# A change to a kernel

A Trainium2 kernel in Tile. Each change is traced through the code before it is run; then its result is given, and at the end why.

## The inputs

From the reference program:

~~~python
D_MODEL = 1024
BATCH = 1
SEQ = 2048
DEPTH = 1
RET_HEADS = 4
RET_DK = 64
RET_DV = 128
RET_CHUNK = 128
RET_ROPE_BASE = 10000.0
SWA_HEADS = 8
SWA_KV_HEADS = 2
SWA_HEAD_DIM = 64
SWA_GROUP = SWA_HEADS // SWA_KV_HEADS
WINDOW = 128
SWA_BLOCK = WINDOW
NUM_BUCKETS = 32
MAX_DISTANCE = 128
RET_QK = RET_HEADS * RET_DK
RET_V = RET_HEADS * RET_DV
SWA_Q = SWA_HEADS * SWA_HEAD_DIM
SWA_KV = SWA_KV_HEADS * SWA_HEAD_DIM
D_MIX = RET_V + SWA_Q
SPLIT_SIZES = (RET_QK, RET_QK, RET_V, RET_V, SWA_Q, SWA_KV, SWA_KV, SWA_Q)
D_IN = sum(SPLIT_SIZES)
NORM_EPS = 1e-6
GN_EPS = 1e-5
NEG_INF = -1e30
kernel_name = "hybrid_retention_swa_sink_layer"
_drawn_inputs = setup_inputs
def setup_inputs(seed: int = 0) -> dict:
    key = jax.random.key(seed)
    ks = jax.random.split(key, 9)
    f32 = jnp.float32
    x = jax.random.normal(ks[0], (BATCH, SEQ, D_MODEL), f32)
    norm_w = 1.0 + 0.02 * jax.random.normal(ks[1], (D_MODEL,), f32)
    w_in = jax.random.normal(ks[2], (D_MODEL, D_IN), f32) * D_MODEL ** -0.5
    ret_norm_w = 1.0 + 0.02 * jax.random.normal(ks[3], (RET_V,), f32)
    q_norm_w = 1.0 + 0.02 * jax.random.normal(ks[4], (SWA_HEAD_DIM,), f32)
    k_norm_w = 1.0 + 0.02 * jax.random.normal(ks[5], (SWA_HEAD_DIM,), f32)
    sinks = 0.5 * jax.random.normal(ks[6], (SWA_HEADS,), f32)
    rel_bias = 0.1 * jax.random.normal(ks[7], (NUM_BUCKETS, SWA_HEADS), f32)
    w_out = jax.random.normal(ks[8], (D_MIX, D_MODEL), f32) * D_MIX ** -0.5
    return {"x": x, "norm_w": norm_w, "w_in": w_in, "ret_norm_w": ret_norm_w,
            "q_norm_w": q_norm_w, "k_norm_w": k_norm_w, "sinks": sinks,
            "rel_bias": rel_bias, "w_out": w_out}
def setup_inputs(seed=0):
    import zlib
    import numpy as np
    out = dict(_drawn_inputs(seed))
    spreads = {}
    factors = {'norm_w': 3.249,
     'ret_norm_w': 7.665,
     'q_norm_w': 8.0,
     'k_norm_w': 8.0,
     'sinks': 8.0,
     'rel_bias': 8.0}
    for name, (base, spread) in spreads.items():
        noise = np.random.default_rng([zlib.crc32(name.encode()), seed]).standard_normal(out[name].shape)
        drawn = base * np.exp(spread * noise) if base else spread * noise
        out[name] = __import__('jax').numpy.asarray(drawn.astype(out[name].dtype))
    for name, factor in factors.items():
        out[name] = (out[name] * factor).astype(out[name].dtype)
    return out
~~~

## The kernel

This version passes the check below. Parts that the changes do not touch are left out, as marked.

~~~python
import bisect
import itertools
import numpy as np
import concourse.bass as bass
import concourse.tile as tile
from concourse import mybir
from concourse._compat import with_exitstack
from concourse.masks import make_identity
F32 = mybir.dt.float32
F32R = mybir.dt.float32r
I32 = mybir.dt.int32
AF = mybir.ActivationFunctionType
ALU = mybir.AluOpType
PSUM = bass.MemoryType.PSUM
DRAM = bass.MemoryType.DRAM
S, D = 2048, 1024
P = 128
NCH = S // P
NP = NCH // 2
KT = D // P
RH, RDK, RDV = 4, 64, 128
AH, KVH, HD = 8, 2, 64
GRP = AH // KVH
NEG = -1e30
NORM_EPS = 1e-6
GN_EPS = 1e-5
RSQRT_MAGIC = 1597463007.0
# ... lines 28 to 35 stand in the diff
class Turns:
    def __init__(self, many):
        groups = [range(p, min(p + many, NP)) for p in range(0, NP, many)]
        self.all = [(m, p) for step in STEPS for group in groups for m in step for p in group]
        self.at = {mp: i for i, mp in enumerate(self.all)}
        self.first = {m: min(self.at[m, p] for p in range(NP)) for m in range(1, 8)}
FOURS, THREES, TWOS = Turns(4), Turns(3), Turns(2)
OPENING = 4
# ... lines 44 to 50 stand in the diff
    def __init__(self, tag=None, shape=None, dtype=F32, name="", share=None, ap=None):
        self.tag, self.shape, self.dtype, self.name, self.share = tag, shape, dtype, name, share
        self.ap, self.left, self.end = ap, 0, 0.0
        self.writer, self.readers = None, []
    def __call__(self):
        return self.ap
class Part(Buf):
    def __init__(self, whole, of):
        super().__init__()
        self.whole, self.of = whole, of
    def __call__(self):
        return self.of(self.whole())
class Op:
    __slots__ = ("cost", "go", "bufs", "new", "due", "after", "left", "ready", "n", "end", "seen", "set", "label", "by")
class Program:
    def __init__(self, alloc, engines):
        self.ops, self.alloc, self.engines = [], alloc, engines
    def op(self, cost, go, r=(), w=(), due=0.0, table=None, label="", also=()):
        o = Op()
        o.cost, o.go, o.due, o.after, o.set, o.label = cost, go, due, [], table, label
        o.n, o.left, o.ready, o.end, o.seen, o.by = len(self.ops), 0, 0.0, 0.0, 0.0, None
        deps = set()
        for b in r:
            if b.writer is not None:
                deps.add(b.writer)
        for b in w:
            if b.writer is not None:
                deps.add(b.writer)
            deps.update(b.readers)
        for b in r:
            b.readers.append(o)
        for b in w:
            b.writer, b.readers = o, []
        o.bufs = list(dict.fromkeys((*r, *w, *also)))
        for b in o.bufs:
            b.left += 1
        o.new = [b for b in (*w, *also) if b.ap is None and b.tag]
        for d in deps:
            if d is not o:
                d.after.append(o)
                o.left += 1
        self.ops.append(o)
        return o
    def emit(self):
# ... lines 95 to 109 left out
        while done < count:
            best = None
            for e, found in avail.items():
                top = None
                base = free[e]
                for due, n, o in found[:48]:
                    if top is not None and top[0] <= base + 1e-9 and not e == "T":
                        break
                    occ, lat, shared = o.cost[e]
# ... lines 119 to 162 left out
            (s, _, _, o, wait), e = best
            occ, lat, shared = o.cost[e]
# ... lines 165 to 209 left out
            for d in o.after:
                d.left -= 1
                same = len(d.cost) == 1 and e in d.cost and e in ("T", "A", "Q") and not o.label.startswith("load")
# ... lines 213 to 225 left out
def dve(n, two=False, lat=0.08):
    return (0.067 + n / 960, 0.067 + n / 960 + lat, two)
def act(n, more=0.0):
    return (0.094 + n / 1200 + more, 0.2 + n / 1200 + more, False)
def pool(n, two=True):
    return (0.05 + n * (2.34e-3 if two else 1.08e-3), 0.13 + n * (2.34e-3 if two else 1.08e-3), True)
def both(n):
    return {"V": dve(n, True)}
def small(n=1):
    return {"V": (0.2 * n, 0.28 * n, True)}
# ... lines 236 to 238 left out
def f32(n, count):
    t = count * (n / 600 + 0.01)
    return {"T": (t, t + 0.25, False)}
def turns(count):
    t = 0.109 * count
    return {"T": (t, t + 0.25, False)}
def dma(kb, issue=0.45):
    return {"Q": (kb / 310, 2.6, issue)}
class Order:
    def __init__(self, tc):
        self.tc, self.last = tc, None
    def put(self, ins):
        if self.last is not None:
            self.tc.add_manual_dep(
                ins.ins,
                self.last.ins.name,
                mybir.DependencyInfo(mybir.DependencyClass.NoSync, mybir.DependencyReason.DATA),
                reason="order of the program",
# ... lines 257 to 262 stand in the diff
    def __getattr__(self, name):
        op = getattr(self.engine, name)
        return lambda *a, **k: self.order.put(op(*a, **k))
@with_exitstack
def layer(ctx, tc, xt, xfirst, xtok, nw, w_in, w_rn, qkw, sinks, biasg, rope, dmask, gpow, w_out, out):
    nc = tc.nc
    order = Order(tc)
    V, G, A, Q, T = (Engine(order, e) for e in (nc.vector, nc.gpsimd, nc.scalar, nc.sync, nc.tensor))
    const = ctx.enter_context(tc.tile_pool(name="const", bufs=1))
    sbuf = ctx.enter_context(tc.tile_pool(name="pool", bufs=1))
    little = ctx.enter_context(tc.tile_pool(name="small", bufs=SMALL))
    psum = ctx.enter_context(tc.tile_pool(name="psum", bufs=1, space=PSUM))
    dram = ctx.enter_context(tc.tile_pool(name="dram", bufs=1, space=DRAM))
    def alloc(b):
        if b.tag == "bank":
# ... lines 278 to 281 left out
        return little.tile(b.shape, F32, tag=b.tag, bufs=COUNTS.get(b.tag, SMALL), name=b.name)
    prog = Program(alloc, {"V": V, "G": G, "A": A, "Q": Q, "T": T})
    op = prog.op
    def kb(name, share, dtype=F32):
        return Buf("k", None, dtype, name, share)
    def hb(name):
        return Buf("h", None, F32, name)
    def sb(name, shape):
        return Buf(name, shape, F32, name)
    def ps(share="rest", name="m"):
        return Buf("bank", None, F32, name, share)
# ... lines 293 to 297 left out
    def given(ap):
        return Buf(ap=ap)
    BESIDE = {"A": (0.4, 3.5, False)}
    def load(b, src, due, kbytes=256, to=lambda t: t, cost=None, also=(), of=lambda t: t):
        op(
            cost or dma(kbytes), lambda e: e.dma_start(to(b()), of(src())), [src], [b], due, label=f"load {b.name}",
            also=also,
        )
    def store(dst, b, due, kbytes=256, of=lambda t: t):
# ... lines 307 to 309 left out
    ident = fixed([P, P], "ident")
    nw_sb = fixed([P, KT], "nw_sb")
    wr = fixed([P, 4], "wr")
# ... lines 313 to 326 left out
    akv_rows = dram.tile([(NCH + 1) * P, 512], F32, name="aq1_dram")
    akv_dram = {c: Buf(name="aq1_dram", ap=akv_rows[(c + 1) * P : (c + 2) * P, :]) for c in range(-1, NCH)}
# ... lines 329 to 333 left out
    def rsqrt(eng, y, x, n, due, yb, xb, tag, cost=None):
# ... lines 335 to 343 left out
        for _ in range(3):
# ... lines 345 to 359 left out
    def split(raw, n, due, share, name, scale=None):
# ... lines 361 to 386 left out
    def combine(a, b, alu, n, due, place=None, share=None, name="", scale=None):
# ... lines 388 to 403 left out
    def weights(src, c0, n, scale, base, seq):
        W = {m: [None] * 4 for m in range(1, 8)}
        at = {m: base + seq.first[m] for m in W}
        col, cols = scale
        def raw(q, i, due):
# ... lines 409 to 414 left out
        def by(k):
            return (col, k) if k < cols else None
        def part(m, i, t, scale=None):
            W[m][i] = split(t, n, at[m] - 1.5 + 0.1 * i, "wh", "w", scale)
# ... lines 419 to 450 left out
    def blocks(src, base, seq, keep):
        B, held = {}, {}
# ... lines 453 to 472 left out
    def kept_blocks(base, seq):
        B = {}
        of = {
            1: lambda p: x_in(2 * p, 0), 2: lambda p: x_in(2 * p, 1), 4: lambda p: x_in(2 * p + 1, 1),
            5: lambda p: s_dram[0][p], 6: lambda p: s_dram[1][p], 7: lambda p: s_dram[2][p], 3: lambda p: s_dram[3][p],
        }
# ... lines 479 to 490 left out
    def opening():
        made = []
        for k in range(KT // 2):
            t, hi, lo = kb("x", "raw"), kb("x", "x", F32R), kb("x", "x", F32R)
            load(t, given(xfirst[k]), -4.95 + 0.1 * k)
            parts = []
# ... lines 497 to 511 left out
    turn = Buf(name="turn", ap=())
    def products(B, W, n, base, seq, sink, plus=None, opening=None):
        s, u, t, bank = {}, {}, {}, {}
        def passes(m, acc, xh, xl, cols, k, d, goes_on, parts, which):
            wh, wl = W[m][k]
            def go(e):
                for i in which:
                    a, b = ((xh, wh), (xh, wl), (xl, wh))[i]
                    e.matmul(
                        acc()[:, :n], a()[:, cols], b()[:, :n], start=(not goes_on and k == i == 0),
                        stop=(k == 3 and i == 2), skip_group_check=goes_on,
                    )
            pairs = ((parts[0], wh), (parts[0], wl), (parts[1], wh))
            reads = list(dict.fromkeys(b for i in which for b in pairs[i]))
            op(f32r(n, len(which)), go, reads, [acc, turn], d, label=f"product {m}", also=(xh, xl, wh, wl))
        for m, p in seq.all:
# ... lines 528 to 533 left out
                bank[p] = ps("first" if opening else "block", "acc")
            acc = bank[p]
# ... lines 536 to 551 left out
            def add(dst, a, acc=acc, due=d - 3):
                op(
                    {"V": dve(n)}, lambda e: e.tensor_tensor(dst()[:, :n], acc()[:, :n], a()[:, :n], ALU.add),
# ... lines 555 to 558 left out
                op(both(n), lambda e: e.tensor_tensor(dst(), dst(), a(), ALU.add), [dst, a], [dst], due, label="more")
# ... lines 560 to 585 left out
    def last_product(x, w, d, t, p):
        (xh, xl), n = x, 256
        for i in range(2):
            acc, c = ps("block", "acc"), slice(i * n, (i + 1) * n)
            for k in range(4):
                wh, wl = w[k]
                def go(e, acc=acc, c=c, wh=wh, wl=wl, k=k):
                    for j, (a, b) in enumerate(((xh, wh), (xh, wl), (xl, wh))):
                        e.matmul(
                            acc()[:, :n], a()[:, k * P : (k + 1) * P], b()[:, c], start=(k == j == 0),
                            stop=(k == 3 and j == 2),
                        )
# ... lines 598 to 600 left out
                {"V": dve(n)}, lambda e, r=r, acc=acc: e.tensor_tensor(r(), acc()[:, :n], r(), ALU.add), [acc, t], [r],
# ... lines 602 to 608 left out
    def norms(base, step):
# ... lines 610 to 620 left out
        due = base + step * NCH
        ms = sb("ms", [P, NCH])
# ... lines 623 to 638 left out
    def retention(at):
        dm = kb("dm", "ret")
        load(dm, given(dmask.rearrange("p h i -> p (h i)")), at(0) - 4)
        state = None
        st = None
        for c in range(NCH):
# ... lines 645 to 654 left out
                def go(e, rp=rp, j=j, r=r, c=c):
                    t = rp().rearrange("p (s c) -> p s c", s=2)[:, :, j * P : (j + 1) * P]
                    e.activation(t, t, AF.Copy, scale=r()[:, c : c + 1])
                op({"A": act(256, 0.09)}, go, [rp, r], [rp], due - 2, label="scale rope")
            tcos, tsin, qk = kb("tcos", "ret"), kb("tsin", "ret"), kb("qk", "ret")
            for i, t in enumerate((tcos, tsin)):
                def go(e, t=t, i=i, a=a, rp=rp):
                    h = "p (h c) -> p h c"
                    e.tensor_tensor(
                        t().rearrange(h, h=2),
                        a().rearrange(h, h=2),
                        rp().rearrange("p (s c) -> p s c", s=2)[:, i : i + 1, :].to_broadcast([P, 2, 256]),
                        ALU.mult,
                    )
                op(both(512), go, [a0, a1, rp], [t], due, label="rotary", also=(a,))
            for i, alu in enumerate((ALU.subtract, ALU.add)):
                def go(e, i=i, alu=alu, tcos=tcos, tsin=tsin, qk=qk):
                    r = "p (h a f) -> p h a f"
                    x, y = (tcos, tsin) if i == 0 else (tsin, tcos)
                    e.tensor_tensor(
                        qk().rearrange("p (a b f) -> p a b f", b=2, f=32)[:, :, i, :],
                        x().rearrange(r, h=2, f=32)[:, 0],
                        y().rearrange(r, h=2, f=32)[:, 1],
                        alu,
                    )
                op(both(256), go, [tcos, tsin], [qk], due + 0.1, label="rotary sum")
            pt, qkT = ps(), kb("qkT", "ret")
            def go(e, pt=pt, qk=qk):
                for i in range(4):
                    e.transpose(pt()[:, i * P : (i + 1) * P], qk()[:, i * P : (i + 1) * P], ident())
            op(turns(4), go, [qk, ident], [pt], due + 0.2, "small", label="turn qk")
            op({"A": act(512)}, lambda e, pt=pt, qkT=qkT: e.activation(qkT(), pt(), AF.Copy), [pt], [qkT], due + 0.3,
               label="qkT")
            halves = (slice(0, 64), slice(64, 128))
# ... lines 689 to 712 stand in the diff
                    {"V": dve(256)},
                    lambda e, sT=sTs[i], pro=pros[i], i=i: e.tensor_tensor(
                        sT(), pro()[:, 256:512], dm()[:, i * 256 : (i + 1) * 256], ALU.mult
                    ),
                    [pros[i], dm], [sTs[i]], due + 0.5, label="decay",
                )
            def go(e, pros=pros, sTs=sTs, v=v, c=c):
                for pr in range(2):
                    for i in range(2):
                        h, s = 2 * pr + i, slice(pr * P, (pr + 1) * P)
                        e.matmul(
                            pros[i]()[:, s], sTs[i]()[:, s], v()[:, h * P : (h + 1) * P], start=(c == 0 and pr == 0),
                            stop=(pr == 1), skip_group_check=True,
                        )
            op(
                f32(P, 4), go, [*sTs, v0, v1], pros, due + 0.6, "small",
                label="outputs", also=(v,),
            )
            if c < NCH - 1:
                pkv, new = ps(), hb("state")
                def go(e, pkv=pkv, qk=qk, v=v):
                    for h in range(RH):
                        r = slice((h % 2) * 64, (h % 2) * 64 + 64)
                        e.matmul(
                            pkv()[r, (h // 2) * P : (h // 2 + 1) * P], qk()[:, 256 + h * 64 : 256 + (h + 1) * 64],
                            v()[:, h * P : (h + 1) * P], start=True, stop=True,
                        )
                op(f32(P, 2.5), go, [qk, v0, v1], [pkv], due - 1.0, "columns", label="update", also=(v,))
                if c == 0:
                    op(
                        {"V": dve(256)}, lambda e, new=new, pkv=pkv: e.tensor_copy(new(), pkv()[:, 0:256]),
# ... lines 744 to 746 left out
                    def go(e, new=new, pkv=pkv, state=state):
                        for pr in range(2):
                            s = slice(pr * P, (pr + 1) * P)
                            e.scalar_tensor_tensor(
                                new()[:, s], state()[:, s], gp()[:, pr : pr + 1], pkv()[:, s],
                                op0=ALU.mult, op1=ALU.add,
                            )
                    op({"V": (0.52, 0.6, False)}, go, [pkv, state, gp], [new], due + 0.6, label="state")
                state = new
            ro = kb("ro", "ret")
            for i in range(2):
                def go(e, ro=ro, pro=pros[i], i=i):
                    by = "p (a b d) -> p a b d"
                    e.activation(
                        ro().rearrange(by, a=2, b=2)[:, :, i, :], pro()[:, 0:256].rearrange("p (a d) -> p a d", a=2), AF.Copy
                    )
# ... lines 763 to 766 left out
            def go(e, st=st, ro=ro, c=c):
                for h in range(RH):
                    e.bn_stats(st()[:, c % NORMED, h, :], ro()[:, h * P : (h + 1) * P])
# ... lines 770 to 772 left out
    def group_norm(st, ros, due):
# ... lines 774 to 776 left out
        for go, r, w in (
# ... lines 778 to 781 left out
            (
                lambda e: e.tensor_scalar(vsum(), vsum(), 1.0 / RDV, GN_EPS, op0=ALU.mult, op1=ALU.add),
                [vsum], [vsum],
            ),
            (lambda e: e.tensor_tensor(vsum(), vsum(), mdif(), ALU.add), [vsum, mdif], [vsum]),
        ):
            op(small(), go, r, w, due, label="group norm")
        rsqrt("V", rg, vsum, n, due, rg, vsum, "rgn")
        op(
            small(), lambda e: e.scalar_tensor_tensor(nmu(), msum(), -0.5, rg(), op0=ALU.mult, op1=ALU.mult),
            [msum, rg], [nmu], due, label="group norm",
        )
        for c, ro in ros:
            def go(e, ro=ro, c=c):
                for h in range(RH):
                    hs, k = slice(h * P, (h + 1) * P), c % NORMED * RH + h
                    e.activation(ro()[:, hs], ro()[:, hs], AF.Identity, scale=rg()[:, k : k + 1], bias=nmu()[:, k : k + 1])
            op({"A": (1.55, 1.65, False)}, go, [ro, rg, nmu], [ro], due + 0.5, label="normalise")
            store(ro_dram[c], ro, due + 0.6)
    def window(at):
        nsnk = fixed([P, AH], "nsnk")
        op(small(), lambda e: e.tensor_scalar(nsnk(), snk(), -1.0, None, op0=ALU.mult), [snk], [nsnk], at(0) - 4)
        op(
            small(),
            lambda e: e.scalar_tensor_tensor(wqk(), wq()[:, 0, :], -(HD**-0.5), wq()[:, 1, :], op0=ALU.mult, op1=ALU.mult),
            [wq], [wqk], at(0) - 4,
        )
        bias_t = [[], []]
# ... lines 810 to 823 stand in the diff
            a, b = kb("aq", "att"), sb("akv", [P, P])
            load(a, aq_dram[0][c], at(c) - 4)
            load(b, aq_dram[1][c], at(c) - 4, 64, of=lambda t: t[:, :P])
# ... lines 827 to 880 stand in the diff
               label="so")
            store(so_dram[c + k], so, due + 2.2)
    def qk_sums(p, row, col, b, due):
        c = 2 * p + row
        m, o = ((512, 0), (128, 8))[col]
        sq, hs = kb("sq", "norm"), qk_batches[p >= FIRST_PAIRS][0]
        at = 2 * (p - FIRST_PAIRS * (p >= FIRST_PAIRS)) + row
        later = due + (22 if row + col == 0 else 3)
        op({"A": act(m)}, lambda e: e.activation(sq()[:, :m], b()[:, :m], AF.Square), [b], [sq], later, label="square qk")
        op(
            {"V": dve(m)},
            lambda e: e.tensor_reduce(
                hs()[:, at, o : o + m // HD], sq()[:, :m].rearrange("p (h d) -> p h d", d=HD), mybir.AxisListType.X, ALU.add
            ),
            [sq], [hs], later, label="sum qk",
        )
        if col == 1:
            op(
                {"A": act(128, 0.09)},
                lambda e: e.activation(b()[:, 128:256], b()[:, 128:256], AF.Copy, scale=rstd_all()[:, c : c + 1]),
                [b, rstd_all], [b], max(due + 1, 36), label="scale v",
            )
        store(aq_dram[col][c], b, due + 10)
    def qk_norms(i, due):
        hs, fac = qk_batches[i]
        c0, n = (0, 2 * FIRST_PAIRS) if i == 0 else (2 * FIRST_PAIRS, NCH - 2 * FIRST_PAIRS)
        flat = "p c h -> p (c h)"
        def by_token(t):
            return t()[:, c0 : c0 + n].unsqueeze(2).to_broadcast([P, n, 10])
        cost = {"G": (0.3 + n * 0.02, 0.36 + n * 0.02, True)}
        op(cost, lambda e: e.tensor_tensor(hs(), hs(), by_token(r2_all), ALU.mult), [hs, r2_all], [hs], due)
        op(
            cost, lambda e: e.tensor_scalar(hs(), hs(), 1.0, NORM_EPS, op0=ALU.mult, op1=ALU.add), [hs], [hs], due
        )
        fv, hv = (Part(t, lambda x: x.rearrange(flat)) for t in (fac, hs))
# ... lines 916 to 924 stand in the diff
            e.tensor_tensor(
                qn().rearrange(hd, d=HD), a().rearrange(hd, d=HD), fac()[:, 0:8].unsqueeze(2).to_broadcast([P, 8, HD]),
                ALU.mult,
            )
        op(both(512), go, [a, facs], [qn], due, label="qn")
        def go(e):
            for g in range(KVH):
                e.scalar_tensor_tensor(
                    kn()[:, g * HD : (g + 1) * HD], b()[:, g * HD : (g + 1) * HD], fac()[:, 8 + g : 9 + g],
                    wqk(), op0=ALU.mult, op1=ALU.mult,
                )
        op({"V": (0.4, 0.48, True)}, go, [b, facs, wqk], [kn], due, label="kn")
        pk, pq = ps(), ps()
        op(
            turns(1), lambda e: e.transpose(pk()[:, 0:P], kn(), ident()), [kn, ident], [pk], due + 0.2, "small",
            label="turn k",
        )
        def go(e):
            for i in range(4):
                e.transpose(pq()[:, i * P : (i + 1) * P], qn()[:, i * P : (i + 1) * P], ident())
        op(turns(4), go, [qn, ident], [pq], due + 0.2, "small", label="turn q")
        qT = kb("qT", "att")
        def go(e):
            b4 = ks_t().rearrange("p (b t) -> p b t", t=P)
            e.activation(
                b4[:, 1:3, :] if slot == 0 else b4[:, 0:4:3, :],
                pk()[:, 0:P].unsqueeze(1).to_broadcast([P, 2, P]), AF.Copy,
            )
        op({"A": act(256)}, go, [pk], [ks_t], due + 0.3, label="ks")
        op({"A": act(512)}, lambda e: e.activation(qT(), pq(), AF.Copy), [pq], [qT], due + 0.35, label="qT")
# ... lines 955 to 1005 stand in the diff
            pm, own = pms[g], owns[g]
            pp, pT = ps(), kb("pT", "att")
# ... lines 1008 to 1020 stand in the diff
        op(
            small(), lambda e: e.tensor_tensor(es(), nm(), nsnk(), ALU.subtract), [*nms, nsnk], [es], due + 1.2,
            label="sink", also=(nm,),
        )
        op({"A": act(8)}, lambda e: e.activation(es(), es(), AF.Exp), [es], [es], due + 1.6, "exp", label="exp sink")
        def go(e):
            e.tensor_tensor(es(), den(), es(), ALU.add)
            e.reciprocal(rden_all[c](), es())
        op(small(2), go, [es, *dens], [es, rden_all[c]], due + 1.8, label="denominator", also=(den,))
        return pTs, owns, own_parts
    mixes = {}
    def gate(n, c, due, g):
        o, pm = kb("go", "mix"), ps()
        load(o, (ro_dram, so_dram)[n][c], due - 4)
        op(
            {"A": act(512, 0.09)},
            lambda e: e.activation(g(), g(), AF.Silu, scale=rstd_all()[:, c : c + 1]),
            [g, rstd_all], [g], due - 1, "silu", label="silu",
        )
        if n == 0:
            op(
                both(512), lambda e: e.tensor_tensor(o(), o(), g(), ALU.mult), [g, o], [o], due,
                label="gate",
            )
        else:
            def go(e):
                gv = g().rearrange("p (m g d) -> p m g d", g=KVH, d=HD)
                rden = rden_all[c]().rearrange("p (m g) -> p m g", g=KVH).unsqueeze(3)
                e.tensor_tensor(gv, gv, rden.to_broadcast([P, GRP, KVH, HD]), ALU.mult)
            op(both(512), go, [g, rden_all[c]], [g], due, label="gate")
        t = o if n == 0 else g
        def go(e):
            for i in range(4):
                e.transpose(pm()[:, i * P : (i + 1) * P], t()[:, i * P : (i + 1) * P], ident())
# ... lines 1055 to 1059 left out
                {"V": dve(512)}, lambda e: e.tensor_tensor(o(), pm(), o(), ALU.mult), [pm, o], [o],
# ... lines 1061 to 1073 left out
    def residual(p, row, col, due):
        res = kb("res", "res")
# ... lines 1076 to 1083 left out
    def go(e):
        for _ in range(WARM):
            e.matmul(pw()[:, 0:256], none()[:, 0:P], none()[:, 0:256], start=True, stop=True)
# ... lines 1087 to 1089 left out
    op(
        dma(64), lambda e: e.dma_start(akv_dram[-1]()[:, 128:256], none()[:, 0:P]), [none], [akv_dram[-1]], 10,
        label="no values",
    )
    n7 = 7 * NP
    def small_loads(due):
        for t, src in ((gp, gpow), (wr, w_rn), (snk, sinks), (wq, qkw)):
            load(t, given(src), due, 16)
    small_loads(20)
    W2 = weights(w_in, 768, 512, (nw_sb, KT), 0, FOURS)
# ... lines 1100 to 1102 left out
    qk_norms(0, FOURS.first[3] + FIRST_PAIRS + 0.5)
    qk_norms(1, n7 + 0.5)
    W1 = weights(w_in, 0, 384, (nw_sb, KT), n7, TWOS)
# ... lines 1106 to 1109 left out
    W3 = weights(w_in, 1792, 512, (nw_sb, KT), 2 * n7, TWOS)
    B3 = kept_blocks(2 * n7, TWOS)
    products(B3, W3, 512, 2 * n7, TWOS, gates)
    W4 = weights(w_out, 0, 512, (wr, 4), 3 * n7, THREES)
    B4 = blocks(lambda p, q, due: mixes[p, q], 3 * n7, THREES, None)
    products(B4, W4, 512, 3 * n7, THREES, result, residual)
    prog.emit()
    layer.time = prog.time
WIN = (52.5, 5.6)
RET = (106.5, 2.8)
# ... lines 1120 to 1126 stand in the diff
    rq, rk, rv, rg, sq, sk, sv, sg = np.split(
        np.arange(2816), np.cumsum([256, 256, 512, 512, 512, 128, 128])
    )
    half = lambda a, h: a.reshape(RH, 2, 32)[:, h, :].ravel()
    pairs = lambda a: a.reshape(KVH, GRP, HD).transpose(1, 0, 2).ravel()
    return np.concatenate(
        [half(rq, 0), half(rk, 0), half(rq, 1), half(rk, 1), rv[:256], pairs(sq), sk, sv, rv[256:], rg, pairs(sg)]
    )
def _rows():
    swa = 512 + np.arange(512).reshape(KVH, GRP, HD).transpose(1, 0, 2).ravel()
    return np.concatenate([np.arange(512), swa])
def _constants():
    gamma = 1.0 - 2.0 ** (-5.0 - np.arange(RH))
    i = np.arange(P)
    inv = np.power(np.float32(10000.0), -np.arange(32, dtype=np.float32) / np.float32(32.0))
    ang = np.arange(S, dtype=np.float32)[:, None] * inv.astype(np.float32)[None, :]
    xi = gamma[None, :] ** (i[:, None] + 1.0)
    zeta = gamma[None, :] ** (P - 1.0 - i[:, None]) * RDK**-0.5
    dec = np.tile(np.concatenate([xi, zeta], axis=1), (NCH, 1))
    tab = [f(ang.astype(np.float64))[:, None, :] * dec[:, :, None] for f in (np.cos, np.sin)]
    rope = np.stack([t.reshape(NCH, P, 256) for t in tab], axis=2).astype(np.float32)
    tri = (i[None, :] >= i[:, None]).astype(np.float64)
    dmask = np.stack([tri * g ** (-float(P)) for g in gamma[[0, 2, 1, 3]]], axis=1).astype(np.float32)
    gc = gamma ** float(P)
    gpow = np.stack([np.repeat(gc[0:2], 64), np.repeat(gc[2:4], 64)], axis=1).astype(np.float32)
    return rope, dmask, gpow
def _bias_index():
    dist = np.arange(P)[:, None] + P - np.arange(2 * P)[None, :]
    n = np.maximum(dist, 0)
# ... lines 1156 to 1162 stand in the diff
    x, norm_w, w_in, ret_norm_w, q_norm_w, k_norm_w, sinks, rel_bias, w_out = (
        np.asarray(a) for a in (x, norm_w, w_in, ret_norm_w, q_norm_w, k_norm_w, sinks, rel_bias, w_out)
    )
    rope, dmask, gpow = _constants()
    idx = _bias_index()
    bias = np.where(idx[..., None] >= 0, rel_bias[np.maximum(idx, 0)], np.float32(NEG)).transpose(1, 0, 3, 2)
    by_head = lambda a, k: np.moveaxis(a.reshape(*a.shape[:k], KVH, GRP, *a.shape[k + 1 :]), k, k + 1)
    x2 = x.reshape(NCH, P, KT, P)
    given = {
        "xt": x2.transpose(0, 3, 2, 1).reshape(NCH, P, KT * P),
        "xfirst": x2[: 2 * OPENING : 2, :, : KT // 2].transpose(2, 3, 0, 1).reshape(KT // 2, P, OPENING * P),
        "xtok": x.reshape(NCH, P, D),
        "nw": norm_w.reshape(KT, P).T,
        "w_in": w_in[:, _columns()],
# ... lines 1177 to 1183 stand in the diff
        "w_out": w_out[_rows()],
    }
    nc = bacc.Bacc("TRN2", target_bir_lowering=False, num_devices=1)
    arrays, args = {}, []
    for name, shape in _SHAPES.items():
        a = np.ascontiguousarray(given[name])
        assert a.shape == shape and a.dtype == np.float32, name
        arrays[f"in_{name}"] = a
        args.append(nc.dram_tensor(f"in_{name}", shape, F32, kind="ExternalInput").ap())
    out = nc.dram_tensor("out_0", (NCH, P, D), F32, kind="ExternalOutput").ap()
# ... lines 1194 to 1196 left out
    return r.results[0]["out_0"].reshape(1, S, D)
~~~

## The check

Each version is built for the chip and then run in the instruction-level simulator with its race detector on. The run must end, and the outputs must be finite and agree with the reference within bounds. A version can fail by a data race, a semaphore race, a deadlock, NaN or inf, wrong values, a read of memory that it has not written, or a refusal by the build. The simulator fills memory that was never written with NaN and refuses most reads of bytes that still belong to an earlier tile. Tile gives a tile its slot at its first write; tiles of one tag take their slots in the order in which the code first writes them, while other ready work may be reordered; a deadlock over slots is found when the kernel is built. The race detector takes semaphore waits and drains, with what follows from them, as order. Queue order serves between TensorE's matmuls and transposes, except in the row-tile case below; on another engine it does not order a compute instruction's write after an earlier compute instruction's read, whatever the distance. It also counts as data races, when nothing orders them, two engines on one PSUM bank and 32-partition quadrant, reads included; two matmuls from different row tiles of one tiling mode into one bank and quadrant; and two Pool instructions in which different Q7 cores both read or both write the same 16 partitions, the cores being counted from each operand's start partition. A wait on an engine's compute instruction covers its earlier compute instructions. Most reads of SBUF or PSUM bytes last written under another tensor's name are refused, padding included.

## Change 1, to the kernel above

~~~diff
--- before.py
+++ after.py
@@ -28,8 +28,8 @@
 FIRST_PAIRS = 2
 NORMED = 4
 CAP = {"k": 93, "h": 6, "bank": 8}
-SMALL, COUNTS = 3, {"ms": 1, "rxt": 1, "rqk0t": 1, "rqk1t": 1, "vn": 2, "vs": 2, "va": 2}
-SHARE = {"x": 8, "raw": 38, "acc": 21, "wr": 20, "wh": 20, "att": 26, "ret": 14, "rin": 14, "gate": 4, "mix": 34, "norm": 6, "res": 6, "first": 5, "block": 3, "rest": 6}
+SMALL, COUNTS = 3, {"ms": 1, "rxt": 1, "rqk0t": 1, "rqk1t": 1}
+SHARE = {"x": 8, "raw": 38, "acc": 21, "wr": 20, "wh": 20, "att": 34, "ret": 14, "rin": 14, "gate": 4, "mix": 34, "norm": 6, "res": 6, "first": 5, "block": 3, "rest": 6}
 AHEAD_OF = {"x": 3.0, "wh": 8.0}
 AHEAD, SPARE, SPARED = 5.0, 3, ("raw", "wr")
 STEPS = ((1, 2), (6,), (5,), (7, 4), (3,))
@@ -44,7 +44,7 @@
 SEM = 0.06
 WARM = 4
 BACKLOG = 1.5
-CUTS = {"quarters": 1, "columns": 2, "both": 2}
+CUTS = {"eighths": 1, "columns": 2, "both": 2}
 ENDS = {"both": 1}
 CHANGE, SOONER, LATER, SETTLED = 0.2, 5.0, 2.0, 1.0
 class Buf:
@@ -257,6 +257,11 @@
             )
         self.last = ins
         return ins
+    def after(self, ins, other):
+        self.tc.add_manual_dep(
+            ins.ins, other.ins.name, mybir.DependencyInfo(mybir.DependencyClass.Sync, mybir.DependencyReason.DATA),
+            reason="same bank",
+        )
 class Engine:
     def __init__(self, order, engine):
         self.order, self.engine = order, engine
@@ -689,24 +694,24 @@
             pros, sTs = [ps(), ps()], [hb("sT"), hb("sT")]
             def go(e, pros=pros, qkT=qkT, state=state):
                 for pr in range(2):
-                    for u, q in enumerate(halves):
+                    for u, q in enumerate(QUARTERS):
                         for i, r in enumerate(halves):
                             o = 256 + pr * P
                             e.matmul(
-                                pros[i]()[q, o : o + P], qkT()[r, o + u * 64 : o + u * 64 + 64],
+                                pros[i]()[q, o : o + P], qkT()[r, o + u * 32 : o + u * 32 + 32],
                                 qkT()[r, pr * P : (pr + 1) * P], start=True, stop=True,
                             )
                 for pr in range(2 if state else 0):
-                    for u, q in enumerate(halves):
+                    for u, q in enumerate(QUARTERS):
                         for i, r in enumerate(halves):
                             o = pr * P
                             e.matmul(
-                                pros[i]()[q, o : o + P], qkT()[r, o + u * 64 : o + u * 64 + 64], state()[r, o : o + P],
+                                pros[i]()[q, o : o + P], qkT()[r, o + u * 32 : o + u * 32 + 32], state()[r, o : o + P],
                                 start=(pr == 0), stop=False, skip_group_check=True,
                             )
             op(
                 f32(P, 2 if c == 0 else 4), go, [qkT] + ([state] if c else []), pros,
-                due + 0.4, "quarters", label="scores",
+                due + 0.4, "eighths", label="scores",
             )
             for i in range(2):
                 op(
@@ -810,14 +815,21 @@
         for k in (1, 0):
             for i in range(GRP):
                 b = kb("bias", "att")
-                load(b, given(biasg[:, k, i, :]), at(0) - 14 + 2 * i, 192, lambda t: t[:, 0:384])
+                load(b, given(biasg[:, k, i, :]), at(0) - 14 + 2 * i, 160, lambda t: t[:, 0:320])
                 op(
-                    {"A": act(384)}, lambda e, b=b: e.activation(b()[:, 0:384], b()[:, 0:384], AF.Copy, scale=-1.0),
+                    {"A": act(320)}, lambda e, b=b: e.activation(b()[:, 0:320], b()[:, 0:320], AF.Copy, scale=-1.0),
                     [b], [b], at(0) - 10 + 2 * i, label="bias",
                 )
                 bias_t[k].append(b)
         ks_t = kb("ks", "att")
         op({"G": (0.3, 0.4, True)}, lambda e: e.memset(ks_t()[:, 0:P], 0.0), [], [ks_t], at(0) - 4, label="no keys")
+        vds = []
+        for _ in range(2):
+            d = kb("vd", "att")
+            quarters = [Part(d, lambda t, r=r: t[r, :]) for r in QUARTERS]
+            for part in quarters[1:3]:
+                op({"G": (0.65, 0.75, True)}, lambda e, part=part: e.memset(part(), 0.0), [], [part], at(0) - 4, label="no vd", also=(d,))
+            vds.append((d, quarters))
         held = []
         for c in range(NCH):
             i = c >= 2 * FIRST_PAIRS
@@ -827,54 +839,52 @@
             fac = Part(qk_batches[i][1], lambda t, k=c - 2 * FIRST_PAIRS * i: t[:, k, :])
             held.append(attend(c, a, b, fac, qk_batches[i][1], at(c), bias_t[c > 0], ks_t, nsnk, held))
             if c % 2:
-                values(c - 1, held, at(c))
+                values(c - 1, held, at(c), *vds[c // 2 % 2])
                 held = []
-    def values_from(c, name, halves, due):
-        t = sb(name, [P, 2 * P])
+    def values_from(c, rows, part, whole, name, due):
+        first = c * P + rows
+        source = [akv_dram[k] for k in range(-1, NCH) if first < (k + 2) * P and first + P > (k + 1) * P]
+        src = akv_rows[first : first + P, 128:256].rearrange("(u p) d -> p u d", p=32)
+        op(
+            dma(64, 0.63), lambda e: e.dma_start(part().rearrange("p (u d) -> p u d", d=P), src), source, [part], due - 4,
+            label="load " + name, also=(whole,),
+        )
+    def values(c, held, due, d, differences):
+        n, s = kb("vn", "att"), kb("vs", "att")
         parts = []
-        for r, h in zip((L, H), halves):
-            part = Part(t, lambda t, r=r: t[r, :].rearrange("p (b d) -> p b d", b=2))
-            first = (c + 1) * P + h * 64
-            rows = akv_rows[first : first + P, 128:256].rearrange("(b p) d -> p b d", p=64)
-            source = [akv_dram[k] for k in range(-1, NCH) if first < (k + 2) * P and first + P > (k + 1) * P]
-            op(
-                dma(64, 0.63), lambda e, part=part, rows=rows: e.dma_start(part(), rows), source, [part], due - 4,
-                label="load " + name, also=(t,),
-            )
-            parts.append(part)
-        return t, parts
-    def values(c, held, due):
-        n, n_parts = values_from(c - 1, "vn", (0, 1), due)
-        s, s_parts = values_from(c, "vs", (1, 0), due)
-        d, d_parts = values_from(c, "va", (0, 2), due)
-        for r, a, b, whole in ((L, d_parts[0], n_parts[0], n), (H, d_parts[1], s_parts[1], s)):
-            op(
-                {"G": pool(256)}, lambda e, r=r, whole=whole: e.tensor_tensor(d()[r, :], d()[r, :], whole()[r, :], ALU.subtract),
-                [a, b], [a], due + 1, label="vd", also=(d, whole),
+        for k, (t, starts) in enumerate(((n, (0, 32, 64, 96)), (s, (32, 64, 96, 0)))):
+            for r, rows in zip(QUARTERS, starts):
+                parts.append(Part(t, lambda t, r=r: t[r, :]))
+                values_from(c + k, rows, parts[-1], t, t.name, due)
+        for k, (place, seen, whole) in enumerate(((differences[0], parts[0], n), (differences[3], parts[7], s))):
+            values_from(c + k, P, place, d, "vd", due)
+            op(
+                both(512), lambda e, place=place, seen=seen: e.tensor_tensor(place(), place(), seen(), ALU.subtract),
+                [place, seen], [place], due + 1, label="vd", also=(d, whole),
             )
         pavs = [ps(), ps()]
         own = held[0][1]
         def go(e):
             by = "p (i u q) -> p i u q"
             for k, whole in enumerate((n, s)):
-                for u in range(2):
+                for u in range(4):
                     for g, r in enumerate((L, H)):
                         e.matmul(
-                            pavs[k]()[r, :].rearrange(by, u=2, q=64)[:, :, u, :], whole()[:, u * P + g * 64 : u * P + g * 64 + 64],
-                            held[k][0][g]().rearrange(by, u=2, q=64)[:, :, u, :],
+                            pavs[k]()[r, :].rearrange(by, u=4, q=32)[:, :, u, :], whole()[:, u * P + g * 64 : u * P + g * 64 + 64],
+                            held[k][0][g]().rearrange(by, u=4, q=32)[:, :, u, :],
                             start=(u == 0), stop=False, skip_group_check=True,
                         )
-            for u in range(2):
-                for g, r in enumerate((L, H)):
+            for u in range(4):
+                for m, r in enumerate(QUARTERS):
                     for k, rows in enumerate((L, H)):
                         e.matmul(
-                            pavs[k]()[r, :].rearrange(by, u=2, q=64)[:, :, u, :],
-                            d()[rows, u * P + g * 64 : u * P + g * 64 + 64],
-                            own[g]()[rows, :].rearrange(by, u=2, q=64)[:, :, u, :],
+                            pavs[k]()[r, :].rearrange(by, u=4, q=32)[:, :, u, :],
+                            d()[rows, u * P + m * 32 : u * P + m * 32 + 32],
+                            own[m // 2]()[rows, :].rearrange(by, u=4, q=32)[:, :, u, :],
                             start=False, stop=True, skip_group_check=True,
                         )
-        reads = [*n_parts, *s_parts, *d_parts, *held[0][0], *held[1][0], *held[0][2], *held[1][2]]
-        op(f32(512, 3), go, reads, pavs, due + 2, "both", label="values", also=(n, s, d, *own))
+        reads = [*parts, *differences, *held[0][0], *held[1][0], *held[0][2], *held[1][2]]
+        op(f32(512, 2.5), go, reads, pavs, due + 2, "both", label="values", also=(n, s, d, *own))
         for k in range(2):
             so = kb("so", "att")
             op({"A": act(512)}, lambda e, so=so, k=k: e.activation(so(), pavs[k](), AF.Copy), [pavs[k]], [so], due + 2.1,
@@ -916,9 +926,10 @@
         rsqrt("G", fv, hv, 10 * n, due, fac, hs, f"rqk{i}", cost)
         op(cost, lambda e: e.tensor_tensor(fac(), fac(), by_token(rstd_all), ALU.mult), [fac, rstd_all], [fac], due)
     L, H = slice(0, 64), slice(64, 128)
+    QUARTERS = [slice(i * 32, i * 32 + 32) for i in range(4)]
     def attend(c, a, b, fac, facs, due, bias_t, ks_t, nsnk, held):
         slot = c % 2
-        x, first = (2, 64) if slot else (0, 0)
+        x, first = (4, 32) if slot else (0, 0)
         qn, kn = kb("qn", "att"), sb("kn", [P, P])
         hd = "p (h d) -> p h d"
         def go(e):
@@ -955,51 +966,58 @@
         nm, den, es = (sb(t, [P, AH]) for t in ("nm", "den", "es"))
         nms, dens = [], []
         pms = [kb("pm", "att") for _ in range(KVH)]
-        for t in range(2):
-            pls = [ps(), ps()]
-            later = due + 0.5 + 0.3 * t
-            def go(e, pls=pls, t=t):
-                for j in range(2):
-                    for u, q in enumerate((L, H)):
-                        for g, r in enumerate((L, H)):
-                            o, k = (2 * t + j) * P + u * 64, slot * 256 + u * 64
-                            e.matmul(
-                                pls[g]()[q, j * 192 : j * 192 + 192], qT()[r, o : o + 64], ks_t()[r, k : k + 192],
-                                start=True, stop=True,
-                            )
-            op(f32(192, 2.2), go, [qT, ks_t], pls, later, "quarters", label="logits")
-            for g in range(KVH):
-                later = due + 0.5 + 0.2 * (2 * t + g)
-                pl, lg, pm = pls[g], kb("lg", "att"), pms[g]
-                part = lambda x, t=t, g=g: x.rearrange("p (t j g) -> p t j g", t=2, j=2)[:, t, :, g]
-                nmp, denp = Part(nm, part), Part(den, part)
-                nms.append(nmp)
-                dens.append(denp)
-                def go(e, pl=pl, lg=lg, t=t, g=g):
-                    for j in range(2):
-                        i, o = 2 * t + j, slice(j * 192, j * 192 + 192)
-                        h = 2 * i + g
-                        e.tensor_tensor_reduce(
-                            lg()[:, o], pl()[:, o], bias_t[i]()[:, g * 192 : g * 192 + 192],
-                            1.0, nsnk()[:, h : h + 1], ALU.add, ALU.min, nm()[:, h : h + 1],
+        pls, weights_of = [ps(), ps(), ps()], {}
+        def go(e):
+            shared = {}
+            for step in range(GRP):
+                for u, q in enumerate(QUARTERS):
+                    for g, r in enumerate((L, H)):
+                        i = (step + 3 * g) % GRP
+                        bank, o = (g, i * 160) if i < 3 else (2, g * 160)
+                        ins = e.matmul(
+                            pls[bank]()[q, o : o + 160], qT()[r, i * P + u * 32 : i * P + u * 32 + 32],
+                            ks_t()[r, slot * 256 + u * 32 : slot * 256 + u * 32 + 160], start=True, stop=True,
                         )
-                op(
-                    {"V": (0.69, 0.82, False)}, go, [pl, nsnk, bias_t[2 * t], bias_t[2 * t + 1]], [lg, nmp],
-                    later, label="bias", also=(nm,),
-                )
-                def go(e, lg=lg):
-                    l4 = lg()[:, 0:384].rearrange("p (j b k) -> p j b k", j=2, b=3)
-                    e.tensor_tensor(l4[:, :, x, :], l4[:, :, 0, :], l4[:, :, 2, :], ALU.min)
-                op({"V": dve(128, True)}, go, [lg], [lg], later + 0.1, label="either")
-                def go(e, lg=lg, pm=pm, t=t, g=g):
-                    for j in range(2):
-                        i = 2 * t + j
-                        h = 2 * i + g
-                        e.activation(
-                            pm()[:, i * P : (i + 1) * P], lg()[:, j * 192 + first : j * 192 + first + P], AF.Exp, scale=-1.0,
-                            bias=nm()[:, h : h + 1], accum_out=den()[:, h : h + 1],
-                        )
-                op({"A": (0.78, 0.92, False)}, go, [lg, nmp], [pm, denp], later + 0.2, "exp", label="exp", also=(nm, den))
+                        if bank == 2 and u in shared:
+                            order.after(ins, shared[u])
+                        elif bank == 2:
+                            shared[u] = ins
+        op(f32(160, 4), go, [qT, ks_t], pls, due + 0.5, "eighths", label="logits")
+        for bank, heads in enumerate(([(i, 0) for i in range(3)], [(i, 1) for i in range(3)], [(3, 0), (3, 1)])):
+            later, n = due + 0.5 + 0.2 * bank, len(heads)
+            pl, lg = pls[bank], kb("lg", "att")
+            part = lambda x, k=bank: x[:, k:6:2] if k < 2 else x[:, 6:8]
+            nmp, denp = Part(nm, part), Part(den, part)
+            nms.append(nmp)
+            dens.append(denp)
+            def go(e, pl=pl, lg=lg, heads=heads):
+                for j, (i, g) in enumerate(heads):
+                    h, o = 2 * i + g, slice(j * 160, j * 160 + 160)
+                    e.tensor_tensor_reduce(
+                        lg()[:, o], pl()[:, o], bias_t[i]()[:, g * 160 : g * 160 + 160],
+                        1.0, nsnk()[:, h : h + 1], ALU.add, ALU.min, nm()[:, h : h + 1],
+                    )
+            op(
+                {"V": (0.312 * n, 0.312 * n + 0.13, False)}, go, [pl, nsnk, *(bias_t[i] for i, _ in heads)], [lg, nmp],
+                later, label="bias", also=(nm,),
+            )
+            def go(e, lg=lg, n=n):
+                l4 = lg()[:, 0 : n * 160].rearrange("p (j b k) -> p j b k", j=n, b=5)
+                e.tensor_tensor(l4[:, :, x, :], l4[:, :, 0, :], l4[:, :, 4, :], ALU.min)
+            op({"V": dve(32 * n, True)}, go, [lg], [lg], later + 0.1, label="either")
+            out = [Part(pms[g], lambda t, i=i: t[:, i * P : (i + 1) * P]) for i, g in heads]
+            def go(e, lg=lg, heads=heads):
+                for j, (i, g) in enumerate(heads):
+                    h, o = 2 * i + g, j * 160 + first
+                    e.activation(
+                        pms[g]()[:, i * P : (i + 1) * P], lg()[:, o : o + P], AF.Exp, scale=-1.0,
+                        bias=nm()[:, h : h + 1], accum_out=den()[:, h : h + 1],
+                    )
+            op(
+                {"A": (0.39 * n, 0.39 * n + 0.14, False)}, go, [lg, nmp], [*out, denp], later + 0.2, "exp", label="exp",
+                also=(nm, den, *pms),
+            )
+            weights_of[bank] = out
         pTs, own_parts = [], []
         owns = [kb("own", "att") for _ in range(KVH)] if slot == 0 else held[0][1]
         for g in range(KVH):
@@ -1008,13 +1026,18 @@
             def go(e, pp=pp, pm=pm):
                 for j in range(GRP):
                     e.transpose(pp()[:, j * P : (j + 1) * P], pm()[:, j * P : (j + 1) * P], ident())
-            op(turns(4), go, [pm, ident], [pp], due + 1.3 + 0.3 * g, "small", label="turn weights")
+            op(
+                turns(4), go, [*weights_of[g], weights_of[2][g], ident], [pp], due + 1.3 + 0.3 * g, "small",
+                label="turn weights", also=(pm,),
+            )
             op({"A": act(512)}, lambda e, pT=pT, pp=pp: e.activation(pT(), pp(), AF.Copy), [pp], [pT], due + 1.4 + 0.3 * g,
                label="pT")
             r = (L, H)[slot]
             part = Part(own, lambda t, r=r: t[r, :])
             def go(e, pT=pT, part=part, r=r):
-                e.affine_select(part(), pT()[r, :], [[0, GRP], [0, 2], [1, 64]], ALU.is_ge, 0.0, base=0, channel_multiplier=-1)
+                e.affine_select(
+                    part(), pT()[r, :], [[0, GRP], [0, 4], [1, 32]], ALU.is_ge, 0.0, base=32 * slot, channel_multiplier=-1
+                )
             op({"G": (0.61, 0.7, True)}, go, [pT], [part], due + 1.5 + 0.3 * g, label="own", also=(own,))
             pTs.append(pT)
             own_parts.append(part)
@@ -1120,7 +1143,7 @@
 GATE = (150.0, 1.2)
 _SHAPES = {
     "xt": (NCH, P, KT * P), "xfirst": (KT // 2, P, OPENING * P), "xtok": (NCH, P, D), "nw": (P, KT), "w_in": (D, 2816), "w_rn": (P, 4),
-    "qkw": (P, 2, HD), "sinks": (P, AH), "biasg": (P, 2, GRP, 384), "rope": (NCH, P, 2, 256),
+    "qkw": (P, 2, HD), "sinks": (P, AH), "biasg": (P, 2, GRP, 320), "rope": (NCH, P, 2, 256),
     "dmask": (P, RH, P), "gpow": (P, 2), "w_out": (D, D),
 }
 def _columns():
@@ -1156,7 +1179,7 @@
     large = 16 + (np.log(np.maximum(n, 1) / 16.0) / np.log(8.0) * 16).astype(np.int64)
     bucket = np.where((dist >= 0) & (dist < P), np.where(n < 16, n, np.minimum(large, 31)), -1)
     first = np.where(np.arange(2 * P)[None, :] < P, -1, bucket)
-    return np.stack([np.concatenate([b[:64, :192], b[64:, 64:]]) for b in (first, bucket)])
+    return np.stack([np.concatenate([b[u : u + 32, u : u + 160] for u in range(0, P, 32)]) for b in (first, bucket)])
 def kernel(x, norm_w, w_in, ret_norm_w, q_norm_w, k_norm_w, sinks, rel_bias, w_out):
     import concourse.bacc as bacc
     from concourse.bass_utils import run_bass_kernel_spmd
@@ -1177,7 +1200,7 @@
         "w_rn": ret_norm_w.reshape(4, P).T,
         "qkw": np.broadcast_to(np.stack([q_norm_w, k_norm_w]), (P, 2, HD)),
         "sinks": np.broadcast_to(by_head(sinks, 0).ravel(), (P, AH)),
-        "biasg": by_head(bias, 2).reshape(P, 2, GRP, 384),
+        "biasg": by_head(bias, 2).reshape(P, 2, GRP, 320),
         "rope": rope,
         "dmask": dmask,
         "gpow": gpow,
~~~

### Trace

1. Hunks in order.
 - Constants: the `vn`/`vs`/`va` counts go, `att` rises 26 to 34, and the set `quarters` becomes `eighths`.
 - `Order.after` adds a Sync dependency.
 - Retention scores: output slices of 64 partitions become 32, in banks `pros[0..1]`.
 - `window`: bias tiles of 384 become 320 columns; two lasting `vd` tiles of tag `k` appear, their quarters 1 and 2 zeroed by Pool.
 - `values`: `n` and `s` become `k` tiles of 512 columns, loaded by quarters; the differences move to Vector; the matmuls go by `u` in 0..3.
 - `attend`: three banks of 160-column logits, `either` over five blocks of 32, weights tracked by head, a new `affine_select` pattern.
 - Host: `biasg` has shape (P, 2, 4, 320).

2. Space. The `k` tag keeps 93 slots of 512 fp32. Three small tags of two [128, 256] tiles go, which frees 6 KiB a partition. No new small tag appears, and banks stay at 8. `att` is a share inside the 93. Space shrinks.

3. Scores. `pros[i]()[q, o : o + P]` takes K=64 from `r` and M=32 from `o + u * 32`, so four starts 0, 32, 64, 96 cover 128 outputs. Could two row tiles meet in one bank? Bank `pros[0]` gets only partitions 0–63 as rows and `pros[1]` only 64–127. The index `i` fixes both, so they do not meet.

4. Accumulation there. The first loop fills columns 256–511. The state loop has `start=(pr == 0)` for every `u`, which clears that quadrant's bits; pr=1 finds columns 128–255 clear and overwrites. `outputs` then adds onto columns 0–255. With c=0 the state loop is empty, and `start=(c == 0 and pr == 0)` clears the whole bank before pr=1 overwrites. The Trainium skill's PSUM page makes the zero region bank × written quadrants, so quarter outputs each clear their own.

5. Logits, run by hand. With `i = (step + 3 * g) % GRP`:
 - step 0: g0 i=0 in bank 0, g1 i=3 in bank 2 at 160;
 - step 1: g0 i=1, g1 i=0 in bank 1;
 - step 2: g0 i=2, g1 i=1;
 - step 3: g0 i=3 in bank 2 at 0, g1 i=2 in bank 1.
 Columns end at 480, inside 512. Bank 0 sees row tile L only and bank 1 H only. Bank 2 sees H at step 0 and L at step 3 on the same quadrant, which would be a conflict between row tiles.

6. Is that conflict ordered? `shared[u] = ins` is set at step 0, and at step 3 `order.after(ins, shared[u])` runs for each of the four `u`. The class is `mybir.DependencyClass.Sync`, unlike the NoSync chain of `put`, so a semaphore wait is asked for. `put` returns `ins`, so both names exist. The lowering of a Sync edge within one engine is not printed; on the lines shown the edge closes the pair.

7. Keys read. Slot 0 reads `ks_t` columns 32u to 32u+160, at most 256; slot 1 reads 256 to 512. The `ks` copy writes blocks 1 and 2 in slot 0 and 0 and 3 in slot 1, and block 0 is zeroed first for c=0. All bytes are written. A query 32u+t needs relative keys t+1 to t+128, and 160 columns hold them.

8. Bias. `b[u : u + 32, u : u + 160]` for u = 0, 32, 64, 96 gives 128×160. After the transpose and `by_head` the shape (128, 2, 4, 2, 160) reshapes to 320, and `g * 160` picks the group. `_SHAPES` agrees, and the load and the negation both stop at 320.

9. Fold. Valid keys in block 0 have t' > t and in block 4 t' <= t, so the minimum of the negated logits picks the real key wherever there is one. Slot 0 folds into block 0 and exponentiates columns 0–127; slot 1 folds into block 4 and takes 32–159. `lg` is read up to n·160, exactly what the bias op wrote (480 or 320).

10. Statistics. `x[:, k:6:2]` gives heads 0, 2, 4 or 1, 3, 5, and `6:8` the last two, matching h = 2i+g. The transposes read `weights_of[g]` (i=0..2) and `weights_of[2][g]` (i=3), so every 128-column part of `pm` has a writer first. `also=(..., *pms)` keeps both tiles alive.

11. Values loaded. `akv_dram[k]` starts at row (k+1)·128, so `first = c * P + rows` begins in the previous chunk. For `n`, partition 32m+p and block u hold relative key block m, matching slot 0. For `s`, starts 32, 64, 96, 0 give blocks 1, 2, 3, 0, matching slot 1's order 1, 2, 3, folded. The highest row read, at c+k=15 with start 96, is 2143 of 2176. `source` names the chunks touched, chunk -1 included, whose columns 128–255 the `no values` DMA writes.

12. Differences. `values_from(c + k, P, ...)` loads block 4 into `d` quarter 0 or 3, and the subtraction removes `parts[0]` or `parts[7]`, both block 0 on the same partitions, so the Vector inputs share a quadrant. Quarters 1 and 2 stay zero from the memsets. Does reuse overtake matmuls? c=1, 5, 9 and 13 use the first tile; the `values` op reads `*differences`, so a later load is a write after those readers, and Tile sees the overlap too.

13. `own`. Slot 0 keeps pT where t − p >= 0 on 0–63: right on 0–31, zero on 32–63. Slot 1 with base 32 keeps 32 − p + t >= 0 on 64–127: rows 96–127 right, while rows 64–95 pass whole but meet zeros in `d`. The count is 4·4·32 = 512. The Pool memsets write disjoint partitions, 32–63 and 64–95; slot reuse before them is left to Tile's releases.

14. Value matmuls. At u=0 `start` clears two quadrants for each `g`, and u=1..3 overwrite clear columns. The correction uses K=64: `pavs[0]` with L only and `pavs[1]` with H only, so one row tile a bank in that mode. The K=128 matmuls before it are of another tiling mode. M=32 at `m * 32` lands on group m//2, matching `own[m // 2]`, and adds where bits are set.

15. Slots. `put` chains instructions in emission order, so first writes follow it. Logits take three banks at once out of a `rest` share of 6, and their readers, the `bias` ops, need no other bank to finish reading. Most of the emitter's allocation code is left out.

16. Weighing: no step yields a fault. The riskiest access is the shared third bank of the logits, closed by `order.after(ins, shared[u])`; legality of K=64, M=32 tiles at partition 96 comes next, and the skill's tiling positions 0/32/64/96 allow it. The version is expected to pass.

Verdict before the run: it passes the check (chance of passing: 82 in 100).

### Result

The version failed with a data race.

~~~text
PsumBankConflict: PSUM bank conflict (core 0): PE WRITE(m_1910) and the earlier PE WRITE(m_1910) both use PSUM bank 5, partitions 0-31, and nothing orders them: the earlier instruction is PE instruction #683 and engine PE is only synchronized with PE instructions through #669. PSUM collision: two Tensor Engine matmuls from different row tiles (stationary operands at SBUF partitions 64 and 0, tiling mode 64x32) write the same PSUM bank quadrant (partitions 0-31 and 0-31) without ordering. The PE array runs different row tiles of one tiling mode concurrently; on trn2 this is NRT error 1004 (PSUM_COLLISION) at 4 or more fp32 columns per matmul and silently wrong sums at 1-2 columns.
Prior Instruction I-1912 :  PE Matmult out=[dt.float32@m_1910_set+160:[[512, 32], [1, 160]]] in=[dt.float32@ks_123_set+32768:[[512, 64], [1, 160]], dt.float32@qT_1883_set+33152:[[512, 64], [1, 32]]] start_tensor_calc=True stop_tensor_calc=True tile_size=(64, 32) tile_position=(64, 0) 
Current Instruction I-1935 :  PE Matmult out=[dt.float32@m_1910_set:[[512, 32], [1, 160]]] in=[dt.float32@ks_123_set:[[512, 64], [1, 160]], dt.float32@qT_1883_set+384:[[512, 64], [1, 32]]] start_tensor_calc=True stop_tensor_calc=True tile_size=(64, 32) tile_position=(0, 0) 
~~~

## Trying a fix

The prior write, I-1912 (PE #683), is step 0, u=0, g=1: head index 3, tile_position (64, 0), bank columns from 160. The current write, I-1935, is step 3, u=0, g=0: qT offset 384 = 3·128, tile_position (0, 0), column 0. That is 23 matmuls later, in the same bank 5 and partitions 0-31. PE is synchronized only through #669, so `order.after(ins, shared[u])` produced no wait: between two TensorE instructions only queue order results, which does not serve across row tiles. The choice `(2, g * 160)` set this off, for every u and chunk. A repair must give each row tile its own bank: four heads need 640 columns, more than 512, so four banks. Two ops of two banks keep the old demand at once. The scores and corrections already split banks by row tile.

~~~diff
--- before.py
+++ after.py
@@ -258,9 +258,4 @@
         self.last = ins
         return ins
-    def after(self, ins, other):
-        self.tc.add_manual_dep(
-            ins.ins, other.ins.name, mybir.DependencyInfo(mybir.DependencyClass.Sync, mybir.DependencyReason.DATA),
-            reason="same bank",
-        )
 class Engine:
     def __init__(self, order, engine):
@@ -967,25 +962,22 @@
         nms, dens = [], []
         pms = [kb("pm", "att") for _ in range(KVH)]
-        pls, weights_of = [ps(), ps(), ps()], {}
-        def go(e):
-            shared = {}
-            for step in range(GRP):
-                for u, q in enumerate(QUARTERS):
-                    for g, r in enumerate((L, H)):
-                        i = (step + 3 * g) % GRP
-                        bank, o = (g, i * 160) if i < 3 else (2, g * 160)
-                        ins = e.matmul(
-                            pls[bank]()[q, o : o + 160], qT()[r, i * P + u * 32 : i * P + u * 32 + 32],
-                            ks_t()[r, slot * 256 + u * 32 : slot * 256 + u * 32 + 160], start=True, stop=True,
-                        )
-                        if bank == 2 and u in shared:
-                            order.after(ins, shared[u])
-                        elif bank == 2:
-                            shared[u] = ins
-        op(f32(160, 4), go, [qT, ks_t], pls, due + 0.5, "eighths", label="logits")
-        for bank, heads in enumerate(([(i, 0) for i in range(3)], [(i, 1) for i in range(3)], [(3, 0), (3, 1)])):
+        pls, weights_of = [ps(), ps(), ps(), ps()], {}
+        for base, steps in ((0, (0, 1, 2)), (2, (3,))):
+            def go(e, base=base, steps=steps):
+                for j, i in enumerate(steps):
+                    for u, q in enumerate(QUARTERS):
+                        for g, r in enumerate((L, H)):
+                            e.matmul(
+                                pls[base + g]()[q, j * 160 : j * 160 + 160], qT()[r, i * P + u * 32 : i * P + u * 32 + 32],
+                                ks_t()[r, slot * 256 + u * 32 : slot * 256 + u * 32 + 160], start=True, stop=True,
+                            )
+            op(
+                f32(160, len(steps)), go, [qT, ks_t], pls[base : base + 2], due + 0.5 + 0.15 * base, "eighths",
+                label="logits",
+            )
+        for bank, heads in enumerate(([(i, 0) for i in range(3)], [(i, 1) for i in range(3)], [(3, 0)], [(3, 1)])):
             later, n = due + 0.5 + 0.2 * bank, len(heads)
             pl, lg = pls[bank], kb("lg", "att")
-            part = lambda x, k=bank: x[:, k:6:2] if k < 2 else x[:, 6:8]
+            part = lambda x, k=bank: x[:, k:6:2] if k < 2 else x[:, k + 4 : k + 5]
             nmp, denp = Part(nm, part), Part(den, part)
             nms.append(nmp)
@@ -1028,5 +1020,5 @@
                     e.transpose(pp()[:, j * P : (j + 1) * P], pm()[:, j * P : (j + 1) * P], ident())
             op(
-                turns(4), go, [*weights_of[g], weights_of[2][g], ident], [pp], due + 1.3 + 0.3 * g, "small",
+                turns(4), go, [*weights_of[g], *weights_of[2 + g], ident], [pp], due + 1.3 + 0.3 * g, "small",
                 label="turn weights", also=(pm,),
             )
~~~

Banks 0 and 2 now receive only row tile L, banks 1 and 3 only H, so no pair in the logits needs an edge. Each op takes two banks, as before change 1. Four `lg` tiles replace three, inside an unchanged 93 slots, and the one-head banks hold 160 columns, read to exactly 160. The main risk is a different schedule or a fault in the new value path, which the early stop left untested. Chance of passing: 80 in 100.

The patched version passed the check.

The run confirms that the collision goes and nothing behind it is reported; the patched version was not run on a chip. The patch cures the fault: `pls[base + g]` gives a bank one row tile. It gives up the packed third bank, so `bias`, `either` and `exp` run four times a chunk, not three. "A repair must give each row tile its own bank" is too strong: a real wait through another engine would serve too.

## Why change 1 failed

The deciding rule is in the Trainium skill's PSUM page and the check text: different row tiles of one tiling mode need ordering on one bank and quadrant. Tile gives two TensorE instructions queue order only. Before the change `pls[g]` kept one group to a bank.

The 160 columns exceed the measured threshold for error 1004. That page also says matmuls start and complete in program order, and 22 lie between, so harm on a chip is unclear and not run.

The trace in hindsight. Step 5 found the exact pair; step 6 closed it wrongly with "on the lines shown the edge closes the pair". It took the class `mybir.DependencyClass.Sync` for a semaphore wait, while admitting that the lowering was not printed. No wait appears in the printed code: `after` only records an edge, between two instructions of one engine. The check text says that queue order does not serve across row tiles, so two groups in one bank should have stayed open. Step 16 repeated the error.

Step 11 is also off: 2143 is the highest row of the quarter loads only. The `P`-offset load of step 12 reaches 2048 + 127 = 2175, still within 2176.

To carry over. When a change packs matmuls from different row tiles of one tiling mode into one PSUM bank and quadrant, do not count a manual Sync edge between two TensorE instructions as a wait; look for a separate bank for each row tile, or for a real semaphore wait or an explicit drain between the two.
